# Two-layer conditioned transformer with Hyena, gated convolution and grouped attention

A Trainium2 kernel in Tile, and a series of changes to it. Each change is traced through the code, then its result is given.

The kernel runs two layers in phases; the changes concern the attention of `phase2`. `attention` walks four head pairs `j`, two halves of 512 queries and nine chunks of 128 keys: TensorE writes scores to `st`, ScalarE writes their `Exp` to a tile `P`, and `drain(2)` multiplies by `V` two chunks later into an accumulator bank. `gather` adds the `P` tiles of even and odd chunks into `e0` and `e1`, and the generator `finish` turns these into row sums by matmuls with `self.ones`, takes the reciprocal, scales the output and stores it to `mixD` through `mix_out`. The generator `maxes` prepares the next pair's maxima one step per chunk, with score banks of tag `S`. Tile derives the semaphores from the accesses, and a tile waits at its first write until the earlier tile in its slot has had its last access.

## The inputs

The reference program's inputs, by name, type and shape:

~~~text
x_prompt: float32 [1, 128, 1024]
x_sample: float32 [1, 1024, 1024]
cache_k: float32 [1, 2, 128, 2, 64]
cache_v: float32 [1, 2, 128, 2, 64]
c: float32 [1, 1024]
c_ctx: float32 [1024]
norm1: float32 [2, 1024]
norm2: float32 [2, 1024]
w_mod: float32 [2, 1024, 6144]
b_mod: float32 [2, 6144]
w_in: float32 [2, 1024, 2048]
q_norm: float32 [2, 64]
k_norm: float32 [2, 64]
conv_dw_w: float32 [2, 31, 256]
conv_dw_b: float32 [2, 256]
conv_gn_w: float32 [2, 256]
conv_gn_b: float32 [2, 256]
conv_pw_w: float32 [2, 256, 256]
conv_pw_b: float32 [2, 256]
hy_short_w: float32 [2, 3, 768]
hy_short_b: float32 [2, 768]
hy_f_w1: float32 [2, 33, 64]
hy_f_b1: float32 [2, 64]
hy_f_w2: float32 [2, 64, 64]
hy_f_b2: float32 [2, 64]
hy_f_w3: float32 [2, 64, 1024]
hy_f_b3: float32 [2, 1024]
hy_freq: float32 [2, 64]
hy_bias: float32 [2, 2, 256]
w_o: float32 [2, 1024, 1024]
ffn_w_up: float32 [2, 1024, 5632]
ffn_dw_w: float32 [2, 3, 5632]
ffn_dw_b: float32 [2, 5632]
ffn_w_down: float32 [2, 2816, 1024]
final_norm: float32 [1024]
~~~

## The kernel

This version passes the check below. Parts that the changes do not touch are left out, as marked.

~~~python
import math
from contextlib import ExitStack
import numpy as np
import concourse.bass as bass
import concourse.tile as tile
from concourse import mybir
F32 = mybir.dt.float32
F32R = mybir.dt.float32r
AF = mybir.ActivationFunctionType
ALU = mybir.AluOpType
AX = mybir.AxisListType
DM = 1024
NP = 128
L = 1024
NT = NP + L
DEPTH = 2
EPS = 1e-6
SQH = math.sqrt(0.5)
SEG = [(0, 384), (384, 768), (768, 1152)]
PARTS = {0: [(0, 0, 128), (1, 128, 384)], 1: [(1, 384, 768)], 2: [(1, 768, 1152)]}
V_N1, V_N2, V_BMOD, V_QN, V_KN, V_CW, V_CB, V_GW, V_GB, V_PB = 0, 8, 16, 64, 65, 66, 128, 130, 132, 134
V_SW, V_SB, V_FW, V_FB, V_FN, NV = 136, 154, 160, 292, 336, 344
RESIDUES = [0, 4, 2, 6, 1, 5, 3, 7]
PAIRS = [(0, 4), (2, 6), (1, 3), (5, 7)]
MIX = [6, 7, 4, 5, 0, 1, 2, 3]
def _split(a):
    a = np.asarray(a, np.float64)
    m, e = np.frexp(a)
    hi = np.ldexp(np.round(m * 4096.0) / 4096.0, e)
    lo = a - hi
    m, e = np.frexp(lo)
    lo = np.ldexp(np.round(m * 4096.0) / 4096.0, e)
    return hi.astype(np.float32), lo.astype(np.float32)
def _constants():
# ... lines 35 to 43 left out
    def pack(mats, pairs):
        out = []
        for pr in pairs:
            h = [_split(m) for r in pr for m in mats[r]]
            out.append(np.concatenate([x[0] for x in h] + [x[1] for x in h], axis=1))
        return np.stack(out)
# ... lines 50 to 85 left out
    m[:64, 256] = 1.0
    m[64:, 257] = 1.0
    m[:, 258:260] = 1.0 / DM
    m[0, 260] = 1.0
    m[64, 261] = 1.0
    c["cst"] = m
    return c
P3_PRIO, P4_PRIO, FIN_PRIO = (75, 45), (170, 140), (170, 120, 0)
SEGF = [(0, 386, 0, 386), (386, 770, 386, 770), (770, 1154, 770, 1152)]
P2_TAPS, TAPS_PRIO = 6, 300
SIDE_TAPS = 10
ORDER = [([10, 11, 12, 13, 14, 15, 0, 4, 5, 1, 8, 6, 9, 7, 2, 3], 9), ([10, 11, 12, 13, 14, 15, 0, 4, 5, 1, 8, 6, 9, 7, 2, 3], 9)]
MX_LAG = 1
def MX_NOW(j, half):
    return j == 0 and half == 0
class Kern:
    def __init__(self, ctx, tc, ins, outs, dbg=None):
        self.tc, self.nc, self.i, self.o = tc, tc.nc, ins, outs
        self.dbg = dbg or {}
        self.one = ctx.enter_context(tc.tile_pool(name="one", bufs=1))
        self.wp = ctx.enter_context(tc.tile_pool(name="wp", bufs=2))
        self.sm = ctx.enter_context(tc.tile_pool(name="sm", bufs=2))
        self.dp = ctx.enter_context(tc.tile_pool(name="dp", bufs=1, space=bass.MemoryType.DRAM))
        self.pa = ctx.enter_context(tc.tile_pool(name="pa", bufs=1, space=bass.MemoryType.PSUM))
        self.n = 0
        self.kept = {}
        self.wl_eng = tc.nc.gpsimd
        self.norm_pool = (2, 5)
    def uid(self):
        self.n += 1
        return self.n
    def ring(self, ctx, name, m, t, side=None):
        r = {}
        if m:
            r["m"] = self.pool(ctx, name + "m", m, side)
        r["t"] = self.psum(ctx, name + "t", t, side)
        return r
    def psum(self, ctx, name, bufs, side=None):
        return ctx.enter_context(self.tc.tile_pool(name=name, bufs=bufs, space=bass.MemoryType.PSUM, side=side, reuse_waits="tile"))
    def use(self, r):
        self.r = r
    def stream(self, gen, r):
        while True:
# ... lines 129 to 131 left out
            finally:
                self.r = old
            if x is Kern:
                return
            yield x
    def pool(self, ctx, name, bufs, side=None):
        return ctx.enter_context(self.tc.tile_pool(name=name, bufs=bufs, side=side, reuse_waits="tile"))
    def M(self, name, dt=F32):
        return self.r["m"].tile([128, 512], dt, tag="m", name=name)
    def T(self, name):
        return self.r["t"].tile([128, 512], F32, tag="t", name=name)
    def N(self, name, tag, bufs, dt=F32):
        return (self.rp if tag == "rp" else self.np).tile([128, 384], dt, tag=tag, name=name, bufs=bufs)
    def A(self, name):
        return self.pa.tile([128, 512], F32, tag="t", name=name)
    def small(self, shape, name, dt=F32, bufs=2):
        return self.sm.tile(shape, dt, tag=name, name=name, bufs=bufs)
    def dram(self, shape, name):
        return self.dp.tile(shape, F32, name=name, tag=name)
    def dump(self, name, ap, off=None):
        if name in self.dbg:
            d = self.dbg[name]
            self.nc.sync.dma_start(d if off is None else off(d), ap)
    def act(self, out, in_, f=AF.Identity, **k):
        return self.nc.scalar.activation(out, in_, f, **k)
    def tt(self, out, a, b, op, eng=None):
        return (eng or self.nc.vector).tensor_tensor(out, a, b, op=op)
    def add(self, out, a, b, eng=None):
        return self.tt(out, a, b, ALU.add, eng)
    def sub(self, out, a, b, eng=None):
        return self.tt(out, a, b, ALU.subtract, eng)
    def mul(self, out, a, b, eng=None):
        return self.tt(out, a, b, ALU.mult, eng)
    def stt(self, out, a, s, b, op0, op1, eng=None):
        return (eng or self.nc.vector).scalar_tensor_tensor(out, a, s, b, op0=op0, op1=op1)
    def hilo(self, hi, lo, src, hi_eng="act", lo_eng=None):
        if hi_eng == "act":
            self.nc.scalar.copy(hi, src)
        else:
            hi_eng.tensor_copy(hi, src)
        self.tt(lo, src, hi.bitcast(F32), ALU.subtract, lo_eng)
    def mm(self, out, l, r, start, stop):
        self.nc.tensor.matmul(out, l, r, start=start, stop=stop)
    def mm3(self, out, lh, ll, rh, rl, start, stop):
        self.mm(out, lh, rh, start, False)
        self.mm(out, lh, rl, False, False)
        self.mm(out, ll, rh, False, stop)
    def tr(self, out, in_):
        n = in_.shape[0]
        self.nc.tensor.transpose(out, in_, self.ident[:n, :n])
    def const(self, out, name, k):
        if (name, k) in self.kept:
            self.nc.sync.dma_start(out.bitcast(F32), self.kept[name, k][:])
        else:
            self.nc.gpsimd.dma_start(out, self.i[name][k])
            d = self.kept[name, k] = self.dram(list(out.shape), f"{name}{k}r")
            self.nc.sync.dma_start(d[:], out.bitcast(F32))
    def wload(self, src):
        nc = self.nc
        raw = self.wp.tile([128, 512], F32, tag="wr", name="wraw", bufs=2)
        wh = self.wp.tile([128, 512], F32R, tag="wh", name="whi", bufs=4)
        wl = self.wp.tile([128, 512], F32R, tag="wl", name="wlo", bufs=4)
# ... lines 194 to 196 left out
    def wqueue(self, srcs, ahead=2, prio=0):
        q, got, pos = list(srcs), [], [0]
        def get(more=ahead):
            k = pos[0]
            pos[0] += 1
            while len(got) < min(len(q), k + 1 + more):
                with self.tc.high_priority(offset=prio):
                    got.append(self.wload(q[len(got)]))
            w, got[k] = got[k], None
            return w
        return get
    def dense(self, w, xh, xl, name, by_seg=False, order=range(8), segs=SEG, tick=None):
        ts = [self.T(name) for _ in segs]
        def part(h, wh, wl, t, a, b):
            for k in range(4):
                n = 4 * h + k
                c = order[n]
                self.mm3(t[:, : b - a], wh[:, 128 * k : 128 * k + 128], wl[:, 128 * k : 128 * k + 128],
                         xh[c][:, a:b], xl[c][:, a:b], n == 0, n == 7)
        if by_seg:
            ws = [w(), w(1)]
            for t, (a, b) in zip(ts, segs):
                for h in range(2):
                    part(h, *ws[h], t, a, b)
        else:
            for h in range(2):
                wp = w()
                for n, (t, (a, b)) in enumerate(zip(ts, segs)):
                    part(h, *wp, t, a, b)
                    if tick is not None:
                        tick(3 * h + n)
        return ts
    def setup(self):
        nc, i = self.nc, self.i
        cst = self.one.tile([128, 262], F32, name="cst")
        nc.sync.dma_start(cst[:], i["cst"])
        self.ident, self.blk, self.sel, self.inv1k = cst[:, :128], cst[:, 128:256], cst[:, 256:258], cst[:, 258:260]
        self.sel4 = cst[:, 260:262]
        self.eps = self.one.tile([128, 3], F32, name="eps")
        nc.vector.memset(self.eps[:, 0:1], EPS)
        nc.vector.memset(self.eps[:, 1:2], 64 * EPS)
        nc.vector.memset(self.eps[:, 2:3], 1.0)
        self.ones = self.eps[:, 2:3].to_broadcast([128, 64])
        cd = self.one.tile([128, 16], F32, name="cd")
        nc.sync.dma_start(cd[:], i["cond"])
        self.vec = []
        for l in range(DEPTH):
            v = self.one.tile([128, NV], F32, name=f"vec{l}")
            nc.sync.dma_start(v[:], i["vec"][l])
            self.vec.append(v)
        self.modT = [self.one.tile([128, 2, 48], F32, name=f"mod{l}") for l in range(DEPTH)]
        self.aff = [self.one.tile([128, 2, 2, 8], F32, name=f"aff{l}") for l in range(DEPTH)]
        self.cwh = [self.one.tile([128, 62], F32, name=f"cwh{l}") for l in range(DEPTH)]
        self.cws = [self.one.tile([128, 30], F32, name=f"cws{l}") for l in range(DEPTH)]
        self.gnh = [self.one.tile([128, 4], F32, name=f"gnh{l}") for l in range(DEPTH)]
        for l in range(DEPTH):
            nc.vector.tensor_scalar(self.cwh[l][:], self.vec[l][:, V_CW : V_CW + 62], 0.5, None, op0=ALU.mult)
            h = self.cwh[l][:].rearrange("p (c k) -> p c k", c=2)
            self.add(self.cws[l][:].rearrange("p (c k) -> p c k", c=2), h[:, :, 0:30:2], h[:, :, 1:31:2])
            nc.vector.tensor_scalar(self.gnh[l][:], self.vec[l][:, V_GW : V_GW + 4], 0.5, None, op0=ALU.mult)
        self.cpad = self.one.tile([128, 8, 32], F32, name="cpad")
        nc.gpsimd.memset(self.cpad[:], 0.0)
        self.act(self.cpad[:, :, 0:2], cd[:].rearrange("p (a b) -> p a b", a=8), AF.Silu)
        self.hidD = self.dram([128, NT], "hidD")
        self.khD = [self.dram([2, 4, 128, 1024], f"khD{l}") for l in range(DEPTH)]
        self.khP = [self.dram([2, 128, 512], f"khP{l}") for l in range(DEPTH)]
        self.xD = self.dram([128, 8, NT], "xD")
        self.g1D = self.dram([5, 128, 512], "g1D")
        self.g2D = self.dram([2, 128, 1153], "g2D")
        self.mixD = [self.dram([2, 8, 128, NT], f"mixD{l}") for l in range(DEPTH)]
        self.qD = self.dram([4, 2, 128, L], "qD")
        self.kD = self.dram([2, 128, NT], "kD")
        self.vD = self.dram([128, 8, 2, 64], "vD")
        self.qpD = self.dram([4, 128, 128], "qpD")
        self.kpD = self.dram([128, 128], "kpD")
        self.vpD = self.dram([128, 128], "vpD")
        self.uD = self.dram([2, 128, NT], "uD")
        self.cD = self.dram([2, 128, NT], "cD")
    def mod(self, l, b, wm, n):
        nc, m = self.nc, None
        for k0 in range(0, 8, n):
            ws = []
            for k in range(k0, k0 + n):
                w = wm.tile([128, 2048], F32, tag="wm", name="wmod")
# ... lines 281 to 287 left out
            if m is None:
                m = wm.tile([128, 512], F32, tag="modm", name="modm", bufs=1)
# ... lines 290 to 306 left out
        yield
    def rms_acc(self, acc, c, x, seg, eng=None):
        a, b = seg
        self.rms_add(acc[:, a:b], x[:, a:b], c == 0, eng)
    def rms_add(self, acc, x, first, eng):
        if first:
            self.act(acc, x, AF.Square)
        else:
            m = self.M("sq")[:, : x.shape[-1]]
            self.act(m, x, AF.Square)
            self.add(acc, acc, m, eng)
    def rms_of(self, acc, seg):
        nc = self.nc
        a, b = seg
# ... lines 321 to 328 left out
    def rms_rows(self, rr):
        R = self.A("rmsb")
        for j in range(3):
            self.mm(R[:, 128 * j : 128 * j + 128], rr[:, j : j + 1].to_broadcast([128, 128]), self.ident, True, True)
        m = self.N("rms", "nsq", 3)
        self.nc.scalar.copy(m[:], R[:, :384])
        return m
    def norm_seg(self, l, which, x, rr, hh, hl, s):
        nc, sh, g = self.nc, 0 if which == 0 else 24, self.nc.gpsimd
        a, b = SEG[s]
        R = self.rms_rows(rr)
        for c in range(8):
            y, xc = self.N("nt", "nw", 4), x(c, a, b)
            hi, lo = hh[c][:, a:b], hl[c][:, a:b]
            AB = [(u - a, v - a, self.aff[l][:, which, cond, c : c + 1], self.modT[l][:, cond, sh + c : sh + c + 1]) for cond, u, v in PARTS[s]]
# ... lines 344 to 353 left out
    def normed_dense2(self, l, which, x, hh, hl, w, name, prio):
        ws = [[w(0), w(0)] for _ in range(2)]
        def part(h, n, t, s):
            a, b = SEG[s]
            for k in range(4):
                for n_, t_ in zip(n, t):
                    wh, wl = ws[n_][h]
                    self.mm3(t_[:, : b - a], wh[:, 128 * k : 128 * k + 128], wl[:, 128 * k : 128 * k + 128],
                             hh[4 * h + k][:, a:b], hl[4 * h + k][:, a:b], h + k == 0, h == 1 and k == 3)
        def norm(s, rr):
            self.norm_seg(l, which, x, rr, hh, hl, s)
# ... lines 365 to 396 left out
    def bcast64(self, r, n0, n1, name):
        R = self.A(name)
        for j in range(n0, n1):
            for u in range(2):
                self.mm(R[64 * u : 64 * u + 64, 128 * (j - n0) : 128 * (j - n0) + 128],
                        r[:, j, u : u + 1].to_broadcast([128, 64]), self.ident, True, True)
        return R
    def sin(self, y, n):
        nc = self.nc
        MAG = 12582912.0
# ... lines 407 to 416 left out
    def filter_mlp(self, fp):
        nc, i = self.nc, self.i
        z, n = fp.tile([128, NT], F32, tag="z", name="z"), fp.tile([128, 384], F32, tag="sn", name="sn")
        y = [fp.tile([128, NT], F32, tag="y0", name="y0"), z]
        hw = fp.tile([128, 259], F32, tag="hw", name="hw")
# ... lines 422 to 435 left out
    def filt_taps(self, l, o, r):
# ... lines 437 to 439 left out
        else:
            w = f.p.tile([128, 256], F32, tag="win", name="win", bufs=2)[:]
# ... lines 442 to 453 left out
        x = f.p.tile([128, 1024], F32R, tag="fe", name="eos", bufs=2)
        self.hilo(x[:, 0:512], x[:, 512:1024], eo[:])
        return x
    def filt_mat(self, p, r, bufs, keep=True):
        t = p.tile([128, 768], F32R, tag="fm", name="fmt", bufs=bufs)
        if keep:
            self.const(t[:], "dfte", r)
        else:
            self.nc.gpsimd.dma_start(t[:], self.i["dfte"][r])
        return t
    def filt(self, l, fp, eng=None, mats=None):
        nc = self.nc
        class f:
            p = fp
            hid = fp.tile([65, NT], F32, tag="fhid", name="fhid", bufs=1)
# ... lines 469 to 476 left out
        for o in range(2):
            f.w3[o] = fp.tile([65, 512], F32, tag="fw3", name="fw3", bufs=1)
# ... lines 479 to 482 left out
            f.hb[o] = fp.tile([1, 256], F32, tag="fhb", name="fhb", bufs=1)
# ... lines 484 to 487 left out
    def filt_one(self, l, o, eng):
        nc, f = self.nc, self.f
        xs = {}
        def two(name):
            t = f.p.tile([128, 1024], F32, tag="fb", name=name, bufs=7)
            return t[:, 0:512], t[:, 512:1024]
# ... lines 494 to 501 left out
        def load(r):
            xs[r] = (self.filt_taps(l, o, r), f.mats[r] if o == 0 and f.mats else self.filt_mat(f.p, r, 3 - l))
        def ahead(r):
            n = RESIDUES.index(r) + 1
            if n < 8:
                load(RESIDUES[n])
# ... lines 508 to 545 left out
        A, B = self.M("fA")[:], self.M("fB")[:]
        C, D = d1i, d3r
# ... lines 548 to 554 left out
        def v(x):
            return x.rearrange("p (c x) -> p c x", c=2)
        for n, (E, X, sc) in enumerate(((E0, O0, 1.0), (E2, O2, 1.0))):
            t = f.p.tile([128, 1024], F32, tag="fb", name="fK", bufs=7)
# ... lines 559 to 563 left out
        for n, sc in ((2, SQH), (3, -SQH)):
            t = f.p.tile([128, 1024], F32, tag="fb", name="fK", bufs=7)
# ... lines 566 to 571 left out
    def filt_prompt(self, l, o, eng=None):
        nc, f = self.nc, self.f
        x = self.filt_taps(l, o, 8)
        F = f.p.tile([128, 768], F32R, tag="fm", name="fmt", bufs=3 - l)
# ... lines 576 to 585 left out
    def H(self, name, dt=F32):
        return self.hy.tile([128, 1024], dt, tag="h", name=name)
    def short(self, l, m, ts):
        nc, v = self.nc, self.vec[l]
        raw = self.hs.tile([128, 1156], F32, tag="raw", name="raw", bufs=1)
# ... lines 591 to 597 left out
        z = self.hs.tile([128, 1156], F32, tag="zs", name="zs", bufs=3)
# ... lines 599 to 604 left out
    def to_tokens(self, zz, ra, rb):
        t = self.T("tok")
        for u, r in enumerate((ra, rb)):
            for c in range(2):
                self.tr(t[:, 256 * u + 128 * c : 256 * u + 128 * c + 128], zz[c][:, 129 + r : 1153 : 8])
        return t
    def to_tokens_p(self, zz):
        t = self.T("tokp")
        for c in range(2):
            self.tr(t[:, 128 * c : 128 * c + 128], zz[c][:, 0:128])
        return t
    def hy_v(self, zz):
# ... lines 617 to 624 left out
        self.up = self.hq.tile([128, 512], F32R, tag="up", name="up", bufs=1)
# ... lines 626 to 638 left out
    def load_g1(self, n):
        g = self.hq.tile([128, 512], F32, tag="g1", name="g1l", bufs=1)
        w = 512 if n < 4 else 256
        self.nc.sync.dma_start(g[:, :w], self.g1D[n, :, :w])
        return g[:, :w]
    def hy_prompt(self, l, o):
        nc = self.nc
        FG = self.hq.tile([128, 1024], F32R, tag="fm", name="pmat", bufs=2)
        for n in range(2):
            self.const(FG[:, 512 * n : 512 * n + 512], "dftp", n)
        F, G = FG[:, 0:512], FG[:, 512:1024]
        X = self.T("xp")
# ... lines 651 to 653 left out
        K = self.hq.tile([128, 1024], F32, tag="kh", name="khatp", bufs=2)
# ... lines 655 to 657 left out
        def v(x):
            return x.rearrange("p (c x) -> p c x", c=2)
        K = v(K[:, :512])
# ... lines 661 to 672 left out
    def hy_conv(self, l, o, mid):
        nc = self.nc
        eng = nc.gpsimd
        def v2(x):
            return x.rearrange("p (c x) -> p c x", c=2)
        def sw(x):
            return v2(x)[:, ::-1, :]
        def v4(t):
            return t[:].rearrange("p (n x) -> p n x", n=4)
        def two(name):
            t = self.H(name)
            return t[:, 0:512], t[:, 512:1024]
        def part(F, n, r):
            t = self.T("ft")
            uh, ul = self.u[r]
            for c in range(2):
                j = 128 * (2 * n + c)
                self.mm3(t[:, 256 * c : 256 * c + 256], F[:, j : j + 128], F[:, 512 + j : 640 + j], uh, ul, True, True)
            return t
        def sd(q):
            F = self.hq.tile([128, 1024], F32R, tag="fm", name="fmat", bufs=2)
# ... lines 694 to 719 left out
        A, C, B, D = (t[:, 256 * k : 256 * k + 256] for k in range(4))
# ... lines 721 to 724 left out
        J, K_ = two("jk")
# ... lines 726 to 730 left out
        Y = []
        for n in range(4):
            X = self.H("X")
# ... lines 734 to 744 left out
            K = self.hq.tile([128, 1024], F32, tag="kh", name="khat", bufs=2)
            nc.sync.dma_start(K[:], self.khD[l][o, n])
            def kb(c):
                return K[:, 512 * c : 512 * c + 512].unsqueeze(1).to_broadcast([128, 2, 512])
# ... lines 749 to 774 left out
        V, W = two("vw")
# ... lines 776 to 790 left out
        for n in range(4):
            Z = self.H("Z")
# ... lines 793 to 805 left out
            F = self.hq.tile([128, 1024], F32R, tag="fm", name="imat", bufs=2)
# ... lines 807 to 814 left out
    def hyena(self, l, za, zb):
# ... lines 816 to 818 left out
        def mid0():
            t = self.hy_prompt(l, 0)
            m = self.M("u2p")
            self.mul(m[:, 0:256], t[:, 0:256], self.load_g1(4))
            self.up = self.hq.tile([128, 512], F32R, tag="up", name="up", bufs=1)
            self.hilo(self.up[:, 0:256], self.up[:, 256:512], m[:, 0:256])
# ... lines 825 to 838 left out
        def mid1():
            for c in range(2):
                g = self.hs.tile([128, 1156], F32, tag="zs", name="g2", bufs=3)
                nc.sync.dma_start(g[:, :1153], self.g2D[c])
                g2.append(g)
                out.append(self.hs.tile([128, NT], F32, tag="zs" if c else "raw", name="hyo", bufs=3 if c else 1))
# ... lines 845 to 867 left out
    def mix_out(self, l, c, x, a, b):
        nc = self.nc
        for p in range(0, b - a, 512):
            n = min(512, b - a - p)
            h, lo = self.M("mh", F32R), self.M("ml", F32R)
            self.hilo(h[:, :n], lo[:, :n], x[:, p : p + n])
            nc.sync.dma_start(self.mixD[l][0, c, :, a + p : a + p + n], h[:, :n].bitcast(F32))
            nc.sync.dma_start(self.mixD[l][1, c, :, a + p : a + p + n], lo[:, :n].bitcast(F32))
        self.dump(f"mix{l}", x, lambda d: d[:, c, a:b])
# ... lines 877 to 889 left out
    def normed(self, l, ts, w, scale, eps, done, dst):
# ... lines 891 to 903 left out
        for s in range(3):
            R = self.bcast64(sd, 3 * s, 3 * s + 3, "nr")
# ... lines 906 to 910 left out
    def do_q(self, l, j, ts):
        return self.normed(l, ts, self.vec[l][:, V_QN : V_QN + 1], 1.0, self.eps[:, 1:2],
                           lambda x: self.nc.sync.dma_start(self.qpD[j], x), lambda p, a, b: self.qD[j, p, :, a:b])
    def do_k(self, l, ts):
        nc = self.nc
        def done(x):
            nc.sync.dma_start(self.kpD[:], x)
            nc.sync.dma_start(self.o["nk"][l], x)
# ... lines 919 to 948 left out
    def do_gate(self, ts):
        ms = []
        for t in ts:
            m = self.N("th", "nw", 4)
            self.act(m[:], t[:, :384], AF.Tanh, scale=0.5)
            ms.append(m)
        return ms
    def do_glu(self, l, c, th, ta):
        for s, (a, b) in enumerate(SEG):
            self.stt(th[s][:], th[s][:], 1.0, ta[s][:, :384], ALU.add, ALU.mult)
            self.nc.sync.dma_start(self.uD[c, :, a:b], th[s][:])
    def open_short(self):
        self.hctx = ExitStack()
        self.hs = self.pool(self.hctx, f"hs{self.uid()}", 1, "right")
    def phase1(self, l, x, pre):
        nc = self.nc
        with ExitStack() as ctx:
            with self.tc.high_priority(offset=P4_PRIO[0] + 40):
                self.np = self.pool(ctx, f"np{l}", 1)
                hp = self.pool(ctx, f"h{l}", 8)
                hh = [hp.tile([128, NT], F32R, tag="hh", name="hh") for _ in range(8)]
                hl = [hp.tile([128, NT], F32R, tag="hl", name="hl") for _ in range(8)]
# ... lines 971 to 979 left out
            def tick(n):
                next(post, None)
                if n % 3 < 2 and bg is not None:
                    next(bg, None)
            for k, m in enumerate(order):
# ... lines 985 to 990 left out
                if m == 11:
# ... lines 992 to 996 left out
                    self.cs = cp.tile([128, 2 * L], F32, tag="cs", name="cs")
                    nc.sync.dma_start(self.cs[:], self.i["rope"])
                    hyr = self.ring(self.hctx, f"y{l}", 3, 3, "right")
                    self.hy = self.pool(self.hctx, f"hy{l}", 8, "right")
                    self.hq = self.pool(self.hctx, f"hq{l}", 1, "right")
                post = iter(())
                if m >= 10:
                    z = self.short(l, m - 10, ts)
                    keep[m] = z
                    if m == 11:
                        bg = self.stream(self.hyena(l, keep[10], keep[11]), hyr)
                    elif m == 13:
                        post = self.stream(self.hy_g1([keep[12], keep[13]]), hyr)
                    elif m >= 14:
                        nc.sync.dma_start(self.g2D[m - 14], z[:, :1153])
                    self.gated = m == 15
                elif m == 4:
                    post = self.do_k(l, ts)
                elif m == 5:
                    post = self.do_v(l, ts)
                elif m < 4:
                    post = self.do_q(l, m, ts)
                elif m >= 8:
                    keep[m] = self.do_gate(ts)
                else:
                    self.do_glu(l, m - 6, keep[m + 2], ts)
                next(post, None)
                if bg is None:
                    for _ in range(4):
                        next(pre, None) if pre is not None else None
                elif m == end:
                    for _ in post:
                        pass
# ... lines 1030 to 1039 left out
    def open_attention(self, l):
        nc = self.nc
        self.actx = ctx = ExitStack()
        self.sp = self.psum(ctx, f"S{l}", 1, "right")
        kp = self.pool(ctx, f"kv{l}", 1, "right")
        self.K1, self.K2 = [], []
        for g in range(2):
            r = slice(64 * g, 64 * g + 64)
            t = kp.tile([128, NT], F32R, tag=f"ka{g}", name="k1")
            nc.gpsimd.dma_start(t[0:64, :].bitcast(F32), self.kD[0, r, :])
            nc.gpsimd.dma_start(t[64:128, :].bitcast(F32), self.kD[1, r, :])
            self.K1.append(t)
            t = kp.tile([66, NT], F32R, tag=f"kb{g}", name="k2")
            nc.gpsimd.memset(t[64:66, :].bitcast(F32), 1.0)
            nc.gpsimd.dma_start(t[0:64, :].bitcast(F32), self.kD[0, r, :])
            self.K2.append(t)
        self.qp = kp
        self.cp = self.pool(ctx, f"cv{l}", 1, "right")
    def phase2(self, l, mods):
        nc = self.nc
        with ExitStack() as ctx:
            tp = self.pool(ctx, f"tp{l}", 1)
            self.ap = self.pool(ctx, f"at{l}", 1)
            kp = self.pool(ctx, f"v{l}", 1)
            main = {"m": self.pool(ctx, f"g{l}", 5), "t": self.pa}
            side = {"m": self.pool(ctx, f"gc{l}", 3), "t": self.pa}
            self.use(main)
            wm = self.pool(ctx, f"wm{l}", 3)
            self.sq = self.psum(ctx, f"s{l}", 1)
            V = self.V = kp.tile([128, 18, 64], F32, tag="v", name="vt")
            nc.sync.dma_start(V[:, 0:16, :], self.vD[:].rearrange("p a b e -> p (a b) e"))
            nc.sync.dma_start(V[:, 16:18, :], self.i["cv"][l].rearrange("p (b e) -> p b e", b=2))
            bgs = [self.stream(self.prompt_attention(l, kp), side), self.stream(self.tapped_conv(l, tp, self.cp), side)]
            if mods is not None:
                bgs.append(self.stream(mods(wm), side))
            self.attention(l, bgs)
# ... lines 1076 to 1079 left out
    def prompt_attention(self, l, kp):
        nc = self.nc
        KP = []
        for g in range(2):
            t = kp.tile([128, 128], F32, tag=f"kp{g}", name="kpt")
# ... lines 1085 to 1087 left out
        VP = kp.tile([128, 128], F32, tag="vp", name="vpt")
        nc.sync.dma_start(VP[:], self.vpD[:])
        for j in range(4):
            g = j // 2
            qp, P = self.M("qp"), self.M("pp")
            nc.sync.dma_start(qp[:, :128], self.qpD[j])
            rs = self.small([128, 2], "prs")
            for hd in range(2):
                r = slice(64 * hd, 64 * hd + 64)
                t = self.T("sp")
                self.mm(t[:, :128], qp[r, :128], KP[g][r, :], True, True)
                nb = self.small([128, 1], "pnb")
                nc.vector.tensor_reduce(nb[:], t[:, :128], op=ALU.max, axis=AX.X)
                nc.vector.tensor_scalar(nb[:], nb[:], -1.0, None, op0=ALU.mult)
                self.act(P[:, 128 * hd : 128 * hd + 128], t[:, :128], AF.Exp, bias=nb[:], accum_out=rs[:, hd : hd + 1])
            nc.vector.reciprocal(rs[:], rs[:])
            yield
            for hd in range(2):
                p = P[:, 128 * hd : 128 * hd + 128]
                nc.vector.tensor_scalar(p, p, rs[:, hd : hd + 1], None, op0=ALU.mult)
            t = self.T("ppt")
            for hd in range(2):
                self.tr(t[:, 128 * hd : 128 * hd + 128], P[:, 128 * hd : 128 * hd + 128])
            m = self.M("ppm")
            nc.scalar.copy(m[:, :256], t[:, :256])
            t = self.T("avp")
            for hd in range(2):
                self.mm(t[64 * hd : 64 * hd + 64, :128], VP[:, 64 * g : 64 * g + 64], m[:, 128 * hd : 128 * hd + 128], True, True)
            if self.dbg:
                x = self.M("dbg")
                nc.scalar.copy(x[:, :128], t[:, :128])
                t = x
            self.mix_out(l, j, t[:, :128], 0, 128)
            yield
    def maxes(self, j):
        nc, g, Q = self.nc, j // 2, []
        for u in range(2):
            r = slice(64 * u, 64 * u + 64)
            a = self.qp.tile([128, L], F32R, tag="q1", name="q1", bufs=4)
            b = self.qp.tile([66, L], F32R, tag="q2", name="q2", bufs=4)
            for k in range(2):
                nc.sync.dma_start(a[64 * k : 64 * k + 64, :].bitcast(F32), self.qD[j, 0, r, :])
            nc.sync.dma_start(b[0:64, :].bitcast(F32), self.qD[j, 1, r, :])
            Q.append((a, b))
        yield Q
        tail = None
        def put(b, half, n):
            t = self.sp.tile([128, 512], F32, tag="S", name="mxt", bufs=3)
            for k in range(4):
                self.tr(t[0:2, 128 * k : 128 * k + 128], n[:, k, :].bitcast(F32))
            nc.scalar.copy(b[64:66, 512 * half : 512 * half + 512], t[0:2, :])
        for half in range(2):
            for a, b in Q:
                m3 = self.small([128, 4, 3], "mx3")
                for k in range(4):
                    i = 512 * half + 128 * k
                    for s in range(3):
                        S = self.sp.tile([128, 512], F32, tag="S", name="S", bufs=3)
                        self.mm(S[:, :384], a[:, i : i + 128], self.K1[g][:, 384 * s : 384 * s + 384], True, True)
                        nc.vector.tensor_reduce(m3[:, k, s : s + 1], S[:, :384], op=ALU.max, axis=AX.X)
                    if k == MX_LAG and tail:
                        put(*tail)
                        tail = None
                    if k == 3:
                        mx, n = self.small([128, 4], "mx"), self.small([128, 4, 2], "nmx", F32R)
                        nc.vector.tensor_reduce(mx[:], m3[:], op=ALU.max, axis=AX.X)
                        nc.vector.tensor_scalar(n[:, :, 0], mx[:], -1.0, None, op0=ALU.mult)
                        self.stt(n[:, :, 1], mx[:], -1.0, n[:, :, 0].bitcast(F32), ALU.mult, ALU.subtract)
                        tail = b, half, n
                        if MX_NOW(j, half):
                            put(*tail)
                            tail = None
                    yield Q
        if tail:
            put(*tail)
            yield Q
    def attention(self, l, bgs):
        nc, ap, K1, K2, V = self.nc, self.ap, self.K1, self.K2, self.V
        pend, acc, fins, part, held = [], {}, [], [], {}
        def gather(j, half, c, P):
            k = c % 2
            if c < 2:
                held[k] = P
            elif j == 3 and half == 1 and c == 8:
                part.append(P)
            else:
                if c < 4:
                    part.append(ap.tile([128, 1024], F32, tag=f"e{k}", name="es", bufs=1))
                self.add(part[k][:], held[k][:] if c < 4 else part[k][:], P[:], None if k else nc.gpsimd)
        def drain(n):
            while len(pend) > n:
                j, half, c, P = pend.pop(0)
                g = j // 2
                if c == 0:
                    acc[0] = [self.sq.tile([128, 512], F32, tag=f"av{u}", name=n) for u, n in enumerate(("av", "avs"))]
                o, sm = acc[0]
                for u in range(2):
                    self.mm(o[64 * u : 64 * u + 64, :], V[:, 2 * c + g, :], P[:, 512 * u : 512 * u + 512], c == 0, c == 8)
                if c == 8:
                    fins.append(self.finish(l, j, half, acc[0], list(part), j == 3 and half == 1))
                    part.clear()
        Q = self.first
        for j in range(4):
            g = j // 2
            cur, mg, nxt = Q, self.maxes(j + 1) if j < 3 else iter(()), None
            for half in range(2):
                for c in range(9):
                    S = self.sq.tile([128, 2, 512], F32, tag="st", name="st")
                    for k, (K, n) in enumerate(((K1[g], 128), (K2[g], 66))):
                        for u in range(2):
                            self.mm(S[:, u, :], K[:n, 128 * c : 128 * c + 128], cur[u][k][:n, 512 * half : 512 * half + 512], k == 0, k == 1)
                    P = ap.tile([128, 1024], F32, tag="p", name="p", bufs=5)
                    self.act(P[:], S[:].rearrange("p a b -> p (a b)"), AF.Exp)
                    nxt = next(mg, nxt)
                    pend.append((j, half, c, P))
                    gather(j, half, c, P)
                    drain(2)
                    for f in fins:
                        next(f, None)
                    for b in bgs:
                        for _ in range(3 if 9 * half + c + 18 * j > 40 else 1):
                            next(b, None)
            Q = nxt
            for Q in mg:
                pass
        drain(0)
        for f in fins:
            for _ in f:
                pass
    def finish(self, l, j, half, av, part, last):
        nc = self.nc
        O, S = self.M("av"), self.M("sums")
        nc.scalar.copy(O[:], av[0][:])
        for n, x in enumerate(part):
            for u in range(2):
                self.mm(av[1][64 * u : 64 * u + 64, :], self.ones, x[:, 512 * u : 512 * u + 512], n == 0, n == len(part) - 1)
        nc.scalar.copy(S[:], av[1][:])
        if last:
            t = self.T("rs")
            for k in range(4):
                self.mm(t[:, 2 * k : 2 * k + 2], S[:, 128 * k : 128 * k + 128], self.sel4, True, True)
            rr = self.small([128, 4, 2], "rs")
            nc.vector.reciprocal(rr[:], t[:, 0:8].rearrange("p (k u) -> p k u", u=2))
            R = self.bcast64(rr, 0, 4, "orr")
        else:
            d, e = self.dram([2, 512], f"sums{l}{j}{half}"), self.dram([2, 512], f"sumr{l}{j}{half}")
            nc.sync.dma_start(d[:], S[0:128:64, :])
            n = self.small([128, 8], "ns")
            nc.sync.dma_start(n[:], d[:].rearrange("u (p e) -> (u p) e", e=8))
            yield
            yield
            nc.vector.reciprocal(n[:], n[:])
            nc.sync.dma_start(e[:].rearrange("u (p e) -> (u p) e", e=8), n[:])
            R = self.M("orr")
            for u in range(2):
                nc.sync.dma_start(R[64 * u : 64 * u + 64, :], e[u : u + 1, :].to_broadcast([64, 512]))
            yield
            yield
        self.mul(O[:], O[:], R[:])
        self.mix_out(l, j, O, 128 + 512 * half, 640 + 512 * half)
        yield
    def taps(self, l, tp):
        nc, v, w = self.nc, self.vec[l], self.cwh[l]
        n = 584
        for c in range(2):
            U = tp.tile([128, 1198], F32, tag="cu", name="cu", bufs=1)
            for p, q in ((0, 15), (143, 158), (1182, 1198)):
                nc.gpsimd.memset(U[:, p:q], 0.0)
            nc.sync.dma_start(U[:, 15:143], self.uD[c, :, 0:128])
            nc.sync.dma_start(U[:, 158:1182], self.uD[c, :, 128:NT])
            e, d = U[:].rearrange("p (m u) -> p u m", u=2)[:, 0, :], U[:].rearrange("p (m u) -> p u m", u=2)[:, 1, :]
            D = tp.tile([128, 598], F32, tag="cd2", name="cd2", bufs=1)
            O = tp.tile([128, 1168], F32, tag="ca", name="ca", bufs=1)
            y0, y1 = O[:].rearrange("p (m u) -> p u m", u=2)[:, 0, :], O[:].rearrange("p (m u) -> p u m", u=2)[:, 1, :]
            h = w[:, 31 * c : 31 * c + 31]
            def low():
                return self.tc.high_priority(offset=-TAPS_PRIO)
# ... lines 1265 to 1268 left out
            Z = None
            for k in range(16 - SIDE_TAPS, 16):
                y = tp.tile([128, n], F32, tag="cz" if Z is None else "cy", name="cz", bufs=1 if Z is None else 2)
                self.act(y[:], e[:, k : k + n], AF.Copy, scale=h[:, 2 * k : 2 * k + 1])
                if Z is None:
                    Z = y
                else:
                    self.add(Z[:], Z[:], y[:], nc.gpsimd)
            for k in range(16):
                with low():
                    s = h[:, 30:31] if k == 15 else self.cws[l][:, 15 * c + k : 15 * c + k + 1]
                    if k == 0:
                        nc.vector.tensor_scalar(y0, d[:, 0:n], s, v[:, V_CB + c : V_CB + c + 1], op0=ALU.mult, op1=ALU.add)
                    else:
                        self.stt(y0, d[:, k : k + n], s, y0, ALU.mult, ALU.add)
# ... lines 1284 to 1297 left out
    def tapped_conv(self, l, tp, cp):
        for n, _ in enumerate(self.taps(l, tp)):
            if n % P2_TAPS == 0:
                yield
        yield from self.conv(l, cp)
    def conv(self, l, cp):
        nc, v, h = self.nc, self.vec[l], self.gnh[l]
        def tile(name, tag, bufs=2, dt=F32):
            return cp.tile([128, 384], dt, tag=tag, name=name, bufs=bufs)
# ... lines 1307 to 1325 left out
        for s, (a, b) in enumerate(SEG):
            xs = []
            for c in range(2):
                d, q, n = ds[2 * s + c], tile("csq", "csq"), 6 * s + 3 * c
                R = self.bcast64(sd, n, n + 3, "cr")
# ... lines 1331 to 1346 left out
    def phase3(self, l, bgf):
# ... lines 1348 to 1350 left out
        x = self.x = [xp.tile([128, NT], F32, tag=f"x{c}", name="xt") for c in range(8)]
        self.acc = xp.tile([128, NT], F32, tag="acc", name="acc")
        with ExitStack() as ctx:
# ... lines 1354 to 1356 left out
            for c in (3, 6, 7, 4, 5, 0, 1, 2):
                mp = self.pool(ctx, f"mix{l}{c}", 1, "right")
                mh[c], ml[c] = (mp.tile([128, NT], F32R, tag=t, name=t) for t in ("mh", "ml"))
# ... lines 1360 to 1379 left out
    def free_x(self):
        self.xs.close()
    def phase4(self, l):
        nc, v, x = self.nc, self.vec[l], self.x
        with ExitStack() as ctx:
            with self.tc.high_priority(offset=P3_PRIO[0] + 40):
                self.np = self.pool(ctx, f"np4{l}", 1)
                hp = self.pool(ctx, f"f{l}", 8)
                hh = [hp.tile([128, NT], F32R, tag="hh", name="hh") for _ in range(8)]
                hl = [hp.tile([128, NT], F32R, tag="hl", name="hl") for _ in range(8)]
# ... lines 1390 to 1392 left out
            pd = [fp.tile([128, 1156], F32, tag=f"pd{k}", name="pd") for k in range(2)]
# ... lines 1394 to 1408 left out
            for kind, c in order:
                if kind == "u":
                    last, us = c == 21, []
                    g = [fp.tile([128, 1154], F32R, tag=t, name=t, bufs=3) for t in ("gh", "gl")]
                    for n, m in enumerate((c + 22, c)):
                        u = fp.tile([128, 1154], F32, tag="u", name="fu", bufs=3)
# ... lines 1415 to 1435 left out
    def up_in(self, p, ts, segs):
        for t, (a, b) in zip(ts, segs):
            for u, v, o in ((a, min(b, 128), 1), (max(a, 128), b, 2)):
                if u < v:
                    self.nc.scalar.copy(p[:, u + o : v + o], t[:, u - a : v - a])
    def up_out(self, l, m, n, p, us, a, b, g):
# ... lines 1442 to 1448 left out
        else:
            y = us[0][:, a:b]
            self.mul(y, y, u)
            self.hilo(g[0][:, a:b], g[1][:, a:b], y)
    def down(self, l, w, k, segs, gg, last):
        x = self.x
        for mm in range(2):
# ... lines 1456 to 1472 left out
    def final(self):
        v = self.vec[0]
        with ExitStack() as ctx:
            with self.tc.high_priority(offset=FIN_PRIO[0] + 40):
                self.np = self.pool(ctx, "npf", 1)
            for s, (a, b) in enumerate(SEG):
                with self.tc.high_priority(offset=FIN_PRIO[s]):
                    rr = self.rms_of(self.acc, (a, b))
                with self.tc.high_priority(offset=FIN_PRIO[s] - 30 if s < 2 else 0):
                    R = self.rms_rows(rr)
# ... lines 1483 to 1492 left out
    def run(self):
        nc = self.nc
        self.setup()
        def x0(c, a, b):
            m = self.N("x0", "rp", 4)
            nc.sync.dma_start(m[:, : b - a], self.i["xT"][:, c, a:b])
            return m[:, : b - a]
# ... lines 1500 to 1503 left out
        self.acc = fp.tile([128, NT], F32, tag="acc", name="acc")
        with ExitStack() as ctx:
# ... lines 1506 to 1509 left out
            mats["win"] = dp.tile([128, 9 * 256], F32, tag="win", name="wins")
# ... lines 1511 to 1515 left out
            def sums(c, segs):
                for a, b in segs:
                    t = xr.tile([128, 384], F32, tag="x", name="xr")
                    nc.sync.dma_start(t[:], self.i["xT"][:, c, a:b])
                    self.rms_add(self.acc[:, a:b], t[:], c == 0, nc.gpsimd)
# ... lines 1521 to 1529 left out
        def mods0(wm):
            for l, b in ((0, 1), (0, 2), (1, 0)):
                yield from self.mod(l, b, wm, 2)
        def mods1(wm):
            for b in (1, 2):
                yield from self.mod(1, b, wm, 2)
# ... lines 1536 to 1547 left out
    def cols(v):
        return v.reshape(-1, 128).T
# ... lines 1550 to 1570 left out
    def pieces(w, m):
        return w.reshape(DEPTH, 2, 4, 128, m, 128).transpose(0, 4, 1, 3, 2, 5).reshape(DEPTH, m, 2, 128, 512)
# ... lines 1573 to 1590 left out
_OUTS = {"y": (128, 8, NT), "nk": (DEPTH, 128, 128), "nv": (DEPTH, 128, 128)}
def _unpack(r):
    y = r["y"].transpose(2, 1, 0).reshape(NT, DM)
    nk = r["nk"].reshape(DEPTH, 2, 64, 128).transpose(0, 3, 1, 2)[None]
    nv = r["nv"].reshape(DEPTH, 2, 64, 128).transpose(0, 3, 1, 2)[None]
    f = np.ascontiguousarray
    return f(y[None, :NP]), f(y[None, NP:]), f(nk), f(nv)
def build(tc, ins, outs, dbg=None):
    with ExitStack() as ctx:
        Kern(ctx, tc, ins, outs, dbg).run()
def kernel(**inputs):
# ... lines 1602 to 1606 left out
    ins = {k[3:]: nc.dram_tensor(k, v.shape, F32, kind="ExternalInput").ap() for k, v in arrays.items()}
    outs = {k: nc.dram_tensor(f"out_{k}", s, F32, kind="ExternalOutput").ap() for k, s in _OUTS.items()}
# ... lines 1609 to 1613 left out
~~~

## The check

Each version is built for the chip and then run in the instruction-level simulator with its race detector on. The run must end, and the outputs must be finite and agree with the reference within bounds. A version can fail by a data race (a PSUM bank conflict among them), a semaphore race, a deadlock, NaN or inf, wrong values, a read of memory that it has not written, or a refusal by the build. The simulator fills memory that was never written with NaN and refuses most reads of bytes that still belong to an earlier tile. Tile gives a tile its slot at its first write; tiles of one tag take their slots in the order in which the code first writes them, while other ready work may be reordered; a deadlock over slots is found when the kernel is built.

## Change 1, to the kernel above

~~~diff
--- before.py
+++ after.py
@@ -1040,7 +1040,7 @@
     def open_attention(self, l):
         nc = self.nc
         self.actx = ctx = ExitStack()
-        self.sp = self.psum(ctx, f"S{l}", 1, "right")
+        self.sp, self.sq, self.sn = self.psum(ctx, f"S{l}", 1, "right"), None, 0
         kp = self.pool(ctx, f"kv{l}", 1, "right")
         self.K1, self.K2 = [], []
         for g in range(2):
@@ -1119,6 +1119,11 @@
                 t = x
             self.mix_out(l, j, t[:, :128], 0, 128)
             yield
+    def sbank(self, name):
+        self.sn += 1
+        if self.sq is None or self.sn % 4:
+            return self.sp.tile([128, 512], F32, tag="S", name=name, bufs=3)
+        return self.sq.tile([128, 512], F32, tag="S4", name=name, bufs=1)
     def maxes(self, j):
         nc, g, Q = self.nc, j // 2, []
         for u in range(2):
@@ -1142,7 +1147,7 @@
                 for k in range(4):
                     i = 512 * half + 128 * k
                     for s in range(3):
-                        S = self.sp.tile([128, 512], F32, tag="S", name="S", bufs=3)
+                        S = self.sbank("S")
                         self.mm(S[:, :384], a[:, i : i + 128], self.K1[g][:, 384 * s : 384 * s + 384], True, True)
                         nc.vector.tensor_reduce(m3[:, k, s : s + 1], S[:, :384], op=ALU.max, axis=AX.X)
                     if k == MX_LAG and tail:
@@ -1179,8 +1184,8 @@
                 j, half, c, P = pend.pop(0)
                 g = j // 2
                 if c == 0:
-                    acc[0] = [self.sq.tile([128, 512], F32, tag=f"av{u}", name=n) for u, n in enumerate(("av", "avs"))]
-                o, sm = acc[0]
+                    acc[0] = self.sq.tile([128, 512], F32, tag="av", name="av")
+                o = acc[0]
                 for u in range(2):
                     self.mm(o[64 * u : 64 * u + 64, :], V[:, 2 * c + g, :], P[:, 512 * u : 512 * u + 512], c == 0, c == 8)
                 if c == 8:
@@ -1217,11 +1222,13 @@
     def finish(self, l, j, half, av, part, last):
         nc = self.nc
         O, S = self.M("av"), self.M("sums")
-        nc.scalar.copy(O[:], av[0][:])
+        nc.scalar.copy(O[:], av[:])
+        yield
+        t = self.sbank("avs")
         for n, x in enumerate(part):
             for u in range(2):
-                self.mm(av[1][64 * u : 64 * u + 64, :], self.ones, x[:, 512 * u : 512 * u + 512], n == 0, n == len(part) - 1)
-        nc.scalar.copy(S[:], av[1][:])
+                self.mm(t[64 * u : 64 * u + 64, :], self.ones, x[:, 512 * u : 512 * u + 512], n == 0, n == len(part) - 1)
+        nc.scalar.copy(S[:], t[:])
         if last:
             t = self.T("rs")
             for k in range(4):
~~~

The change drops the second accumulator from `acc[0]`, takes the sum bank in `finish` from a new `sbank` shared with `maxes`, and adds a `yield` before the sum matmuls. Two things are to be checked: whether every `sbank` tile can get its `S` or `S4` slot without a cyclic wait, and whether the sum matmuls read the old `e0` and `e1` tiles before `gather` refills their single slots.

Pool `self.sq` held two banks for `st` and one each for `av0` and `av1`; it now holds `st`, `av` and `S4`, again four. `open_attention` sets `self.sq` to `None`, so `sbank` uses only `S` until `phase2` opens the pool. Each `sbank` tile is written and read, by `tensor_reduce` in `maxes` or `nc.scalar.copy(S[:], t[:])` in `finish`, with no `yield` between; the `mxt` tile in `put` likewise. At each first write, all readers of earlier tiles of the tag stand earlier in the code, so no wait points forward.

Chunk 8 is popped during chunk 1 of the next half, where `finish` copies `av`. The sum matmuls follow during chunk 2, after `gather` has issued the add into the new `e0`. That add waits for the old `e0`'s release, which includes these matmuls. Besides the constant `self.ones` they need only the old adds and an `sbank` slot, both settled by code before the new add. The new `e1` comes at chunk 3, behind them. No circle forms, and the sums read the old tiles.

Verdict: it passes the check.

Result: the version passed the check.

## Change 2, to the kernel above

~~~diff
--- before.py
+++ after.py
@@ -86,8 +86,6 @@
     m[:64, 256] = 1.0
     m[64:, 257] = 1.0
     m[:, 258:260] = 1.0 / DM
-    m[0, 260] = 1.0
-    m[64, 261] = 1.0
     c["cst"] = m
     return c
 P3_PRIO, P4_PRIO, FIN_PRIO = (75, 45), (170, 140), (170, 120, 0)
~~~

The change removes the two assignments that put 1.0 into columns 260 and 261 of the `cst` constant. Two things are to be checked: whether `cst` still has the 262 columns that `setup` loads and slices, and whether `self.sel4` still picks the partitions of `sums` that hold the two heads' totals in the `last` branch of `finish`.

`setup` loads `cst` into a tile of `[128, 262]`, and `self.sel4 = cst[:, 260:262]` slices its last two columns. Item assignment never changes an array's shape, so the removed lines leave the width of `m` alone, and the load and the slices still fit.

In `finish`, rows 0 to 63 of `sums` all hold head 0's totals and rows 64 to 127 head 1's, because the 64-column `self.ones` repeats each sum. The kernel sets only row 0 of column 260 and row 64 of column 261. For each total to be counted once, the other entries must be zero, so `m` is zero where nothing is assigned.

With both lines gone, `sel4` is zero throughout. At `j == 3 and half == 1` the four matmuls into `t[:, 2 * k : 2 * k + 2]` add finite sums times zero, which gives 0 in all eight columns. `nc.vector.reciprocal` of these zeros makes every element of the small tile `rs` infinite, and `bcast64` spreads it into the factor of `O`.

Verdict: it produces NaN or inf.

Result: the version produced NaN or inf.

~~~text
NonfiniteError: rs_6544 has 8192 nonfinite elements, 100%
~~~

## Change 3, to the kernel above

~~~diff
--- before.py
+++ after.py
@@ -86,8 +86,8 @@
     m[:64, 256] = 1.0
     m[64:, 257] = 1.0
     m[:, 258:260] = 1.0 / DM
-    m[0, 260] = 1.0
-    m[64, 261] = 1.0
+    m[0:128:64, 260] = 1.0
+    m[32:128:64, 261] = 1.0
     c["cst"] = m
     return c
 P3_PRIO, P4_PRIO, FIN_PRIO = (75, 45), (170, 140), (170, 120, 0)
@@ -232,11 +232,11 @@
         nc.sync.dma_start(cst[:], i["cst"])
         self.ident, self.blk, self.sel, self.inv1k = cst[:, :128], cst[:, 128:256], cst[:, 256:258], cst[:, 258:260]
         self.sel4 = cst[:, 260:262]
-        self.eps = self.one.tile([128, 3], F32, name="eps")
+        self.ones = self.one.tile([128, 32], F32, name="ones")
+        nc.gpsimd.memset(self.ones[:], 1.0)
+        self.eps = self.one.tile([128, 2], F32, name="eps")
         nc.vector.memset(self.eps[:, 0:1], EPS)
         nc.vector.memset(self.eps[:, 1:2], 64 * EPS)
-        nc.vector.memset(self.eps[:, 2:3], 1.0)
-        self.ones = self.eps[:, 2:3].to_broadcast([128, 64])
         cd = self.one.tile([128, 16], F32, name="cd")
         nc.sync.dma_start(cd[:], i["cond"])
         self.vec = []
@@ -1163,17 +1163,7 @@
             yield Q
     def attention(self, l, bgs):
         nc, ap, K1, K2, V = self.nc, self.ap, self.K1, self.K2, self.V
-        pend, acc, fins, part, held = [], {}, [], [], {}
-        def gather(j, half, c, P):
-            k = c % 2
-            if c < 2:
-                held[k] = P
-            elif j == 3 and half == 1 and c == 8:
-                part.append(P)
-            else:
-                if c < 4:
-                    part.append(ap.tile([128, 1024], F32, tag=f"e{k}", name="es", bufs=1))
-                self.add(part[k][:], held[k][:] if c < 4 else part[k][:], P[:], None if k else nc.gpsimd)
+        pend, acc, fins = [], {}, []
         def drain(n):
             while len(pend) > n:
                 j, half, c, P = pend.pop(0)
@@ -1183,9 +1173,15 @@
                 o, sm = acc[0]
                 for u in range(2):
                     self.mm(o[64 * u : 64 * u + 64, :], V[:, 2 * c + g, :], P[:, 512 * u : 512 * u + 512], c == 0, c == 8)
+                if c % 2 == 0 and c < 8:
+                    acc[1] = P
+                else:
+                    for n, x in enumerate((acc[1], P) if c < 8 else (P,)):
+                        for u in range(2):
+                            r = 64 * n + 32 * u
+                            self.mm(sm[r : r + 32, :], self.ones[:], x[:, 512 * u : 512 * u + 512], c == 1, c == 8 if n == 0 else c == 7)
                 if c == 8:
-                    fins.append(self.finish(l, j, half, acc[0], list(part), j == 3 and half == 1))
-                    part.clear()
+                    fins.append(self.finish(l, j, half, acc[0], j == 3 and half == 1))
         Q = self.first
         for j in range(4):
             g = j // 2
@@ -1200,7 +1196,6 @@
                     self.act(P[:], S[:].rearrange("p a b -> p (a b)"), AF.Exp)
                     nxt = next(mg, nxt)
                     pend.append((j, half, c, P))
-                    gather(j, half, c, P)
                     drain(2)
                     for f in fins:
                         next(f, None)
@@ -1214,13 +1209,10 @@
         for f in fins:
             for _ in f:
                 pass
-    def finish(self, l, j, half, av, part, last):
+    def finish(self, l, j, half, av, last):
         nc = self.nc
         O, S = self.M("av"), self.M("sums")
         nc.scalar.copy(O[:], av[0][:])
-        for n, x in enumerate(part):
-            for u in range(2):
-                self.mm(av[1][64 * u : 64 * u + 64, :], self.ones, x[:, 512 * u : 512 * u + 512], n == 0, n == len(part) - 1)
         nc.scalar.copy(S[:], av[1][:])
         if last:
             t = self.T("rs")
@@ -1230,14 +1222,16 @@
             nc.vector.reciprocal(rr[:], t[:, 0:8].rearrange("p (k u) -> p k u", u=2))
             R = self.bcast64(rr, 0, 4, "orr")
         else:
-            d, e = self.dram([2, 512], f"sums{l}{j}{half}"), self.dram([2, 512], f"sumr{l}{j}{half}")
-            nc.sync.dma_start(d[:], S[0:128:64, :])
-            n = self.small([128, 8], "ns")
-            nc.sync.dma_start(n[:], d[:].rearrange("u (p e) -> (u p) e", e=8))
-            yield
-            yield
-            nc.vector.reciprocal(n[:], n[:])
-            nc.sync.dma_start(e[:].rearrange("u (p e) -> (u p) e", e=8), n[:])
+            d, e = self.dram([2, 2, 512], f"sums{l}{j}{half}"), self.dram([2, 512], f"sumr{l}{j}{half}")
+            nc.sync.dma_start(d[:].rearrange("a u x -> (a u) x"), S[0:128:32, :])
+            n = self.small([128, 2, 8], "ns")
+            for a in range(2):
+                nc.sync.dma_start(n[:, a], d[a].rearrange("u (p e) -> (u p) e", e=8))
+            yield
+            yield
+            self.add(n[:, 0], n[:, 0], n[:, 1])
+            nc.vector.reciprocal(n[:, 0], n[:, 0])
+            nc.sync.dma_start(e[:].rearrange("u (p e) -> (u p) e", e=8), n[:, 0])
             R = self.M("orr")
             for u in range(2):
                 nc.sync.dma_start(R[64 * u : 64 * u + 64, :], e[u : u + 1, :].to_broadcast([64, 512]))
~~~

The change replaces `gather` with matmuls in `drain` that sum chunk pairs into four 32-partition strips of `sm`, and adapts `sel4`, `ones` and `finish`. Two things are to be checked: whether `drain` keeps its bound `n` through the inner loop so that every entry of `pend` is consumed, and whether each strip of `sm` starts and stops its own accumulation group over the right chunks.

`drain(n)` tests `while len(pend) > n`, and `for n, x in enumerate(...)` assigns that same local `n`. An odd chunk leaves `n` at 1, chunk 8 leaves it at 0, and an even chunk below 8 leaves it alone. Inside the chunk loop this only drains early. In every half the call at chunk 7 pops chunks 5 and 6, and the call at chunk 8 finds a length of 2, so chunks 7 and 8 remain.

After the last half, `drain(0)` pops chunk 7 and leaves `n` at 1. One entry remains, `1 > 1` is false, and chunk 8 of `j` 3, half 1 is never popped. Its `finish` is never created.

The strips' flags are right: each starts at `c == 1` in its own quadrant, and stops at 8 for the even chunks and at 7 for the odd. The missing `finish` decides. `mix_out` never writes columns 640 to 1152 of index 3 in `mixD`, so 512 of its 1152 columns keep the NaN of unwritten memory.

Verdict: it produces NaN or inf.

Result: the version produced NaN or inf.

~~~text
NonfiniteError: mixD0_109 has 65536 nan elements, 44.44444444444444%
~~~

## Change 4, to the kernel above

~~~diff
--- before.py
+++ after.py
@@ -86,8 +86,6 @@
     m[:64, 256] = 1.0
     m[64:, 257] = 1.0
     m[:, 258:260] = 1.0 / DM
-    m[0, 260] = 1.0
-    m[64, 261] = 1.0
     c["cst"] = m
     return c
 P3_PRIO, P4_PRIO, FIN_PRIO = (75, 45), (170, 140), (170, 120, 0)
@@ -232,11 +230,11 @@
         nc.sync.dma_start(cst[:], i["cst"])
         self.ident, self.blk, self.sel, self.inv1k = cst[:, :128], cst[:, 128:256], cst[:, 256:258], cst[:, 258:260]
         self.sel4 = cst[:, 260:262]
-        self.eps = self.one.tile([128, 3], F32, name="eps")
+        self.ones = self.one.tile([128, 32], F32, name="ones")
+        nc.gpsimd.memset(self.ones[:], 1.0)
+        self.eps = self.one.tile([128, 2], F32, name="eps")
         nc.vector.memset(self.eps[:, 0:1], EPS)
         nc.vector.memset(self.eps[:, 1:2], 64 * EPS)
-        nc.vector.memset(self.eps[:, 2:3], 1.0)
-        self.ones = self.eps[:, 2:3].to_broadcast([128, 64])
         cd = self.one.tile([128, 16], F32, name="cd")
         nc.sync.dma_start(cd[:], i["cond"])
         self.vec = []
@@ -1163,17 +1161,7 @@
             yield Q
     def attention(self, l, bgs):
         nc, ap, K1, K2, V = self.nc, self.ap, self.K1, self.K2, self.V
-        pend, acc, fins, part, held = [], {}, [], [], {}
-        def gather(j, half, c, P):
-            k = c % 2
-            if c < 2:
-                held[k] = P
-            elif j == 3 and half == 1 and c == 8:
-                part.append(P)
-            else:
-                if c < 4:
-                    part.append(ap.tile([128, 1024], F32, tag=f"e{k}", name="es", bufs=1))
-                self.add(part[k][:], held[k][:] if c < 4 else part[k][:], P[:], None if k else nc.gpsimd)
+        pend, acc, fins = [], {}, []
         def drain(n):
             while len(pend) > n:
                 j, half, c, P = pend.pop(0)
@@ -1183,9 +1171,15 @@
                 o, sm = acc[0]
                 for u in range(2):
                     self.mm(o[64 * u : 64 * u + 64, :], V[:, 2 * c + g, :], P[:, 512 * u : 512 * u + 512], c == 0, c == 8)
+                if c % 2 == 0 and c < 8:
+                    acc[1] = P
+                else:
+                    for k, x in enumerate((acc[1], P) if c < 8 else (P,)):
+                        for u in range(2):
+                            r = 64 * k + 32 * u
+                            self.mm(sm[r : r + 32, :], self.ones[:], x[:, 512 * u : 512 * u + 512], c == 1, c == (7 if k else 8))
                 if c == 8:
-                    fins.append(self.finish(l, j, half, acc[0], list(part), j == 3 and half == 1))
-                    part.clear()
+                    fins.append(self.finish(l, j, half, acc[0], j == 3 and half == 1))
         Q = self.first
         for j in range(4):
             g = j // 2
@@ -1200,7 +1194,6 @@
                     self.act(P[:], S[:].rearrange("p a b -> p (a b)"), AF.Exp)
                     nxt = next(mg, nxt)
                     pend.append((j, half, c, P))
-                    gather(j, half, c, P)
                     drain(2)
                     for f in fins:
                         next(f, None)
@@ -1214,13 +1207,10 @@
         for f in fins:
             for _ in f:
                 pass
-    def finish(self, l, j, half, av, part, last):
+    def finish(self, l, j, half, av, last):
         nc = self.nc
         O, S = self.M("av"), self.M("sums")
         nc.scalar.copy(O[:], av[0][:])
-        for n, x in enumerate(part):
-            for u in range(2):
-                self.mm(av[1][64 * u : 64 * u + 64, :], self.ones, x[:, 512 * u : 512 * u + 512], n == 0, n == len(part) - 1)
         nc.scalar.copy(S[:], av[1][:])
         if last:
             t = self.T("rs")
@@ -1230,14 +1220,16 @@
             nc.vector.reciprocal(rr[:], t[:, 0:8].rearrange("p (k u) -> p k u", u=2))
             R = self.bcast64(rr, 0, 4, "orr")
         else:
-            d, e = self.dram([2, 512], f"sums{l}{j}{half}"), self.dram([2, 512], f"sumr{l}{j}{half}")
-            nc.sync.dma_start(d[:], S[0:128:64, :])
-            n = self.small([128, 8], "ns")
-            nc.sync.dma_start(n[:], d[:].rearrange("u (p e) -> (u p) e", e=8))
-            yield
-            yield
-            nc.vector.reciprocal(n[:], n[:])
-            nc.sync.dma_start(e[:].rearrange("u (p e) -> (u p) e", e=8), n[:])
+            d, e = self.dram([2, 2, 512], f"sums{l}{j}{half}"), self.dram([2, 512], f"sumr{l}{j}{half}")
+            nc.sync.dma_start(d[:].rearrange("a u x -> (a u) x"), S[0:128:32, :])
+            n = self.small([128, 2, 8], "ns")
+            for a in range(2):
+                nc.sync.dma_start(n[:, a], d[a].rearrange("u (p e) -> (u p) e", e=8))
+            yield
+            yield
+            self.add(n[:, 0], n[:, 0], n[:, 1])
+            nc.vector.reciprocal(n[:, 0], n[:, 0])
+            nc.sync.dma_start(e[:].rearrange("u (p e) -> (u p) e", e=8), n[:, 0])
             R = self.M("orr")
             for u in range(2):
                 nc.sync.dma_start(R[64 * u : 64 * u + 64, :], e[u : u + 1, :].to_broadcast([64, 512]))
~~~

The change sums chunk pairs by matmuls in `drain` into four 32-partition strips of `sm`, drops `gather`, and removes the assignments to columns 260 and 261 of `cst`. Two things are to be checked: whether the rows that `S[0:128:32, :]` reads match the strips' chunk and head order, and whether `self.sel4` adds the right strips per head in the `last` branch of `finish`.

Strip `r = 64 * k + 32 * u` sums head `u`, over even chunks for `k` 0 and odd chunks for `k` 1. Rows 0, 32, 64 and 96, which `S[0:128:32, :]` reads, are thus (k, u) = (0, 0), (0, 1), (1, 0) and (1, 1). `d` of `[2, 2, 512]` takes them as `(a u)`, so `n[:, 0]` and `n[:, 1]` hold the even and odd sums of the same heads, and their sum is the total. The seven halves that take this branch get right totals.

The last half instead multiplies `S` by `self.sel4`, columns 260 and 261 of `cst`. The kernel above sets one row in each and needs zero in the others, since `sums` repeats its totals over the rows; unassigned entries of `m` are therefore zero. The diff removes both assignments and adds none, so no strip is selected for either head. The four matmuls write 0 to `t[:, 0:8]`, and `nc.vector.reciprocal` fills the whole small tile `rs` with infinities.

Verdict: it produces NaN or inf.

Result: the version produced NaN or inf.

~~~text
NonfiniteError: rs_6598 has 8192 nonfinite elements, 100%
~~~

## Change 5, to the kernel above

~~~diff
--- before.py
+++ after.py
@@ -86,8 +86,8 @@
     m[:64, 256] = 1.0
     m[64:, 257] = 1.0
     m[:, 258:260] = 1.0 / DM
-    m[0, 260] = 1.0
-    m[64, 261] = 1.0
+    m[0:128:64, 260] = 1.0
+    m[32:128:64, 261] = 1.0
     c["cst"] = m
     return c
 P3_PRIO, P4_PRIO, FIN_PRIO = (75, 45), (170, 140), (170, 120, 0)
@@ -232,11 +232,11 @@
         nc.sync.dma_start(cst[:], i["cst"])
         self.ident, self.blk, self.sel, self.inv1k = cst[:, :128], cst[:, 128:256], cst[:, 256:258], cst[:, 258:260]
         self.sel4 = cst[:, 260:262]
-        self.eps = self.one.tile([128, 3], F32, name="eps")
+        self.ones = self.one.tile([128, 32], F32, name="ones")
+        nc.gpsimd.memset(self.ones[:], 1.0)
+        self.eps = self.one.tile([128, 2], F32, name="eps")
         nc.vector.memset(self.eps[:, 0:1], EPS)
         nc.vector.memset(self.eps[:, 1:2], 64 * EPS)
-        nc.vector.memset(self.eps[:, 2:3], 1.0)
-        self.ones = self.eps[:, 2:3].to_broadcast([128, 64])
         cd = self.one.tile([128, 16], F32, name="cd")
         nc.sync.dma_start(cd[:], i["cond"])
         self.vec = []
@@ -1163,17 +1163,7 @@
             yield Q
     def attention(self, l, bgs):
         nc, ap, K1, K2, V = self.nc, self.ap, self.K1, self.K2, self.V
-        pend, acc, fins, part, held = [], {}, [], [], {}
-        def gather(j, half, c, P):
-            k = c % 2
-            if c < 2:
-                held[k] = P
-            elif j == 3 and half == 1 and c == 8:
-                part.append(P)
-            else:
-                if c < 4:
-                    part.append(ap.tile([128, 1024], F32, tag=f"e{k}", name="es", bufs=1))
-                self.add(part[k][:], held[k][:] if c < 4 else part[k][:], P[:], None if k else nc.gpsimd)
+        pend, acc, fins = [], {}, []
         def drain(n):
             while len(pend) > n:
                 j, half, c, P = pend.pop(0)
@@ -1183,9 +1173,15 @@
                 o, sm = acc[0]
                 for u in range(2):
                     self.mm(o[64 * u : 64 * u + 64, :], V[:, 2 * c + g, :], P[:, 512 * u : 512 * u + 512], c == 0, c == 8)
+                if c % 2 == 0 and c < 8:
+                    acc[1] = P
+                else:
+                    for k, x in enumerate((acc[1], P) if c < 8 else (P,)):
+                        for u in range(2):
+                            r = 64 * k + 32 * u
+                            self.mm(sm[r : r + 32, :], self.ones[:], x[:, 512 * u : 512 * u + 512], c == 1, c == (7 if k else 8))
                 if c == 8:
-                    fins.append(self.finish(l, j, half, acc[0], list(part), j == 3 and half == 1))
-                    part.clear()
+                    fins.append(self.finish(l, j, half, acc[0], j == 3 and half == 1))
         Q = self.first
         for j in range(4):
             g = j // 2
@@ -1196,11 +1192,10 @@
                     for k, (K, n) in enumerate(((K1[g], 128), (K2[g], 66))):
                         for u in range(2):
                             self.mm(S[:, u, :], K[:n, 128 * c : 128 * c + 128], cur[u][k][:n, 512 * half : 512 * half + 512], k == 0, k == 1)
-                    P = ap.tile([128, 1024], F32, tag="p", name="p", bufs=5)
+                    P = ap.tile([128, 1024], F32, tag="p", name="p", bufs=4)
                     self.act(P[:], S[:].rearrange("p a b -> p (a b)"), AF.Exp)
                     nxt = next(mg, nxt)
                     pend.append((j, half, c, P))
-                    gather(j, half, c, P)
                     drain(2)
                     for f in fins:
                         next(f, None)
@@ -1214,13 +1209,10 @@
         for f in fins:
             for _ in f:
                 pass
-    def finish(self, l, j, half, av, part, last):
+    def finish(self, l, j, half, av, last):
         nc = self.nc
         O, S = self.M("av"), self.M("sums")
         nc.scalar.copy(O[:], av[0][:])
-        for n, x in enumerate(part):
-            for u in range(2):
-                self.mm(av[1][64 * u : 64 * u + 64, :], self.ones, x[:, 512 * u : 512 * u + 512], n == 0, n == len(part) - 1)
         nc.scalar.copy(S[:], av[1][:])
         if last:
             t = self.T("rs")
@@ -1230,14 +1222,16 @@
             nc.vector.reciprocal(rr[:], t[:, 0:8].rearrange("p (k u) -> p k u", u=2))
             R = self.bcast64(rr, 0, 4, "orr")
         else:
-            d, e = self.dram([2, 512], f"sums{l}{j}{half}"), self.dram([2, 512], f"sumr{l}{j}{half}")
-            nc.sync.dma_start(d[:], S[0:128:64, :])
-            n = self.small([128, 8], "ns")
-            nc.sync.dma_start(n[:], d[:].rearrange("u (p e) -> (u p) e", e=8))
-            yield
-            yield
-            nc.vector.reciprocal(n[:], n[:])
-            nc.sync.dma_start(e[:].rearrange("u (p e) -> (u p) e", e=8), n[:])
+            d, e = self.dram([2, 2, 512], f"sums{l}{j}{half}"), self.dram([2, 512], f"sumr{l}{j}{half}")
+            nc.sync.dma_start(d[:].rearrange("a u x -> (a u) x"), S[0:128:32, :])
+            n = self.small([128, 2, 8], "ns")
+            for a in range(2):
+                nc.sync.dma_start(n[:, a], d[a].rearrange("u (p e) -> (u p) e", e=8))
+            yield
+            yield
+            self.add(n[:, 0], n[:, 0], n[:, 1])
+            nc.vector.reciprocal(n[:, 0], n[:, 0])
+            nc.sync.dma_start(e[:].rearrange("u (p e) -> (u p) e", e=8), n[:, 0])
             R = self.M("orr")
             for u in range(2):
                 nc.sync.dma_start(R[64 * u : 64 * u + 64, :], e[u : u + 1, :].to_broadcast([64, 512]))
~~~

The change sums chunk pairs by matmuls in `drain` into four 32-partition strips of `sm`, drops `gather`, adapts `sel4` and `finish`, and cuts tag `p` to four buffers. Two things are to be checked: whether the tile held in `acc[1]` and those in `pend` fit four `p` slots without a cyclic wait, and whether `self.sel4` and `S[0:128:32, :]` match the strips' layout.

A new `P` is first written before that iteration's `drain(2)`, when `pend` holds the two preceding chunks. The chunk popped last may sit in `acc[1]`, if it is even and below 8. That is at most three live tiles plus the new one, four in all. An odd chunk or chunk 8 is read only when popped, two iterations after its write; a held even chunk is read again with its successor, three iterations after. The tile four iterations back thus has all its readers earlier in the code, and the slot wait cannot close a circle.

Strip `r = 64 * k + 32 * u` holds head `u`. Column 260 has ones at rows 0 and 64 and column 261 at rows 32 and 96, so each adds one head's even and odd strips. `S[0:128:32, :]` reads the four strips as `(a u)`, and `self.add` joins `a` 0 and 1. Each strip starts at `c == 1`; the Trainium skill's PSUM page states that such a start clears only the quadrants written, so the four groups share the bank safely.

Verdict: it passes the check.

Result: the version passed the check.
